# A change to a kernel

A Trainium2 kernel in raw Bass. Each change is traced through the code before it is run; then its result is given, and at the end why.

## The inputs

From the reference program:

~~~python
D_MODEL = 1024
BATCH = 1
SEQ = 256
DEPTH = 2
N_A_LAYERS = DEPTH // 2
N_B_LAYERS = DEPTH - N_A_LAYERS
D_FF = 4 * D_MODEL
NORM_EPS = 1e-6
CHUNK = 128
SGU_WIDTH = D_MODEL
SGU_GROUPS = 8
SGU_GROUP_DIM = SGU_WIDTH // SGU_GROUPS
N_HEADS = 16
N_KV_HEADS = 4
HEADS_PER_GROUP = N_HEADS // N_KV_HEADS
HEAD_DIM = D_MODEL // N_HEADS
CMP_BLOCK = 32
CMP_STRIDE = 16
CMP_HIDDEN = 4 * HEAD_DIM
SEL_BLOCK = 64
N_SELECT = 16
WINDOW = 512
Q_BLOCK = 16
N_BRANCH = 3
FORCE_SCORE = 1e4
DEPTH_2 = 1
GRID_W = 64
CTX_LEN = 256
D_MIX = D_MODEL
GLA_WIDTH = D_MIX // 2
GLA_HEADS = 4
GLA_DV = GLA_WIDTH // GLA_HEADS
GLA_DK = GLA_DV // 2
GLA_QK = GLA_HEADS * GLA_DK
GLA_LOWRANK = 16
GLA_TAU = 16.0
GLA_CHUNK = 64
SC_WIDTH = D_MIX - GLA_WIDTH
D_FF_2 = 2816
EPS = 1e-6
COL_K = 0
COL_V = COL_K + GLA_QK
COL_AF = COL_V + GLA_WIDTH
COL_AB = COL_AF + GLA_LOWRANK
COL_Q = COL_AB + GLA_LOWRANK
COL_OG = COL_Q + GLA_QK
COL_SB = COL_OG + GLA_WIDTH
COL_SC = COL_SB + SC_WIDTH
def setup_inputs(seed=0):
    out = dict(first_inputs(seed))
    for name, value in second_inputs(seed + 1).items():
        if name != "x":
            out[name + "_2"] = value
    return out
def setup_inputs(seed=0):
    import zlib
    import numpy as np
    out = dict(_drawn_inputs(seed))
    spreads = {}
    factors = {'a_ln_b': 3.484,
     'cmp_b1': 5.343,
     'cmp_b2': 3.077,
     'ctx_2': 3.372,
     'b_ada_2': 4.681,
     'g_post_mix_2': 3.356,
     'g_post_ffn_2': 3.361,
     'b_af_2': 5.338,
     'b_ab_2': 5.387,
     'g_head_2': 8.0,
     'b_sc_2': 32.502,
     'b_cf_2': 8.0}
    for name, (base, spread) in spreads.items():
        noise = np.random.default_rng([zlib.crc32(name.encode()), seed]).standard_normal(out[name].shape)
        drawn = base * np.exp(spread * noise) if base else spread * noise
        out[name] = jnp.asarray(drawn.astype(out[name].dtype))
    for name, factor in factors.items():
        out[name] = (out[name] * factor).astype(out[name].dtype)
    return out
~~~

## The kernel

This version passes the check below. Parts that the changes do not touch are left out, as marked.

~~~python
import concourse.bass as bass
from concourse import mybir
F32 = mybir.dt.float32
F32R = mybir.dt.float32r
BF16 = mybir.dt.bfloat16
I8 = mybir.dt.int8
ALU = mybir.AluOpType
ACT = mybir.ActivationFunctionType
AX = mybir.AxisListType
P = 128
T = 256
D = 1024
KT = D // P
# ... lines 14 to 23 left out
X_BANKS = (4, 5, 0, 1)
STAGES = ["x", "gmlp", "ffn0", "attn", "ffn1", "gla", "ffn2"]
class Plan:
# ... lines 27 to 31 left out
        self.bank = []
# ... lines 33 to 57 left out
    def last_use(self, bank, before=None):
        n = len(self.bank) if before is None else before
# ... lines 60 to 64 left out
def build(nc, I, out, upto="ffn2"):
# ... lines 66 to 72 left out
    S0X, S0, G0A, S0B, S1, G0B, SKV, G1A, S2X, S1B, S2, G1B, G2A, S2B, G2B = range(15)
# ... lines 74 to 76 left out
    CHUNKS = [4 if b in TWO_TILES or b in (S2X, S2) else 8 for b in range(15)]
    FIRST = [sum(CHUNKS[:b]) for b in range(16)]
    PE_BATCHES = (S0X, S0, G0A, S0B, S2X, S2, G2B)
    TURNED_WITH = {G0B: S1, G1A: SKV, S2B: G2A}
# ... lines 81 to 85 left out
    def row_tile(b, i):
        return i + 4 if b == S2 else i
# ... lines 88 to 130 left out
    FF_ENDS = {0: {6: G0B, 14: G1A}, 1: {2: G1B, 14: S2B}}
# ... lines 132 to 205 left out
    def sb(name, shape, dt=F32, off=None):
# ... lines 207 to 210 left out
        return nc.alloc_sbuf_tensor_at(name, shape, dt, offset=take(size) if off is None else off)
# ... lines 212 to 216 left out
    hcat = sb("hcat", [P, KT, 2, T], F32R, take(16384 + H_PLACE) + H_PLACE)
    hh, hl = hcat[:, :, 0, :], hcat[:, :, 1, :]
    oK = take(16384 + H_PLACE)
    gcat = sb("gcat", [P, KT, 2, T], F32R, oK + H_PLACE)
    gh, gl = gcat[:, :, 0, :], gcat[:, :, 1, :]
    oS = take(24576)
    yg = sb("yg", [P, 2, D], F32, oS)
    diag2 = sb("diag2", [P, 2, KT, P], F32R, oS)
    diag2_gla = sb("diag2_gla", [P, 2, KT, P], F32R, oS + 4096)
    diag2_att = sb("diag2_att", [P, 2, KT, P], F32R, oK + 8192)
    t32 = sb("t32", [P, KT, T], F32, oS + 8192)
    h32 = sb("h32", [P, KT, T], F32, oS + 16384)
    gain = sb("gain", [P, D], F32, oS + 16384)
    junk = [t32[:, 2 * i:2 * i + 2, :].rearrange("p k t -> p (k t)") for i in range(4)]
# ... lines 231 to 241 left out
    mod = sb("mod", [P, 16, 16])
    coef = sb("coef", [P, 14, KT])
    coef2 = sb("coef2", [P, 2, KT], F32R)
    csil = sb("csil", [P, 24])
    cpad = sb("cpad", [P, 2, KT, 32])
# ... lines 247 to 284 left out
    u_fm = rK("u_fm", [P, KT, T])
# ... lines 286 to 317 left out
    qT = sb("qT", [P, KT, T], F32, oK)
# ... lines 319 to 378 left out
    banks = nc.alloc_psum_tensor("bank", [P, 8 * 512], F32)
    ps = [banks[:, 512 * i:512 * i + 512] for i in range(8)]
    def four(buf, slot):
        return buf[:, slot, 0:1024].rearrange("p (k a c) -> p k a c", a=4, c=32)
    def four_times(buf, slot):
        return four(buf, slot)[:, :, 0:1, :].broadcast_to([P, KT, 4, 32])
# ... lines 385 to 403 left out
    (A_N0, G_N1, A_N2, G_N3, A_KV, A_N4, G_N5, A_N6, G_N7, A_N8, A_N9, G_N10, A_N11, G_N12) = range(14)
    COEFS = {S0: (A_N0, C_NORM[0][0]), G0A: (G_N1, C_NORM[0][1]), S0B: (A_N2, C_NORM[0][2]), G0B: (G_N3, C_NORM[0][3]),
             S1: (A_N4, C_NORM[1][0]), SKV: (A_KV, C_KVN), G1A: (G_N5, C_NORM[1][1]), S1B: (A_N6, C_NORM[1][2]),
             G1B: (G_N7, C_NORM[1][3]), S2: (A_N8, C_PREMIX), CTX: (A_N9, C_PREMIX), G2A: (G_N10, C_POSTMIX),
             S2B: (A_N11, C_PREFFN), G2B: (G_N12, C_POSTFFN)}
# ... lines 409 to 415 left out
    s_sqx, s_xd, s_xT = sem("x_squares"), sem("norm_diagonal"), sem("x_normed_and_transposed")
    s_xn = sem("second_tile_normed")
    s_t, s_hh, s_h = sem("modulated"), sem("h_hi_ready"), sem("h_ready")
# ... lines 419 to 461 left out
    def part(qt, br):
        return slice(PART[qt, br], PART[qt, br] + P * (qt + 1))
# ... lines 464 to 497 left out
    with block:
# ... lines 499 to 502 left out
        def _(sp):
# ... lines 504 to 532 left out
            for i in range(4):
# ... lines 534 to 537 left out
                tt, n = i // 2, slice(512 * (i % 2), 512 * (i % 2) + 512)
# ... lines 539 to 541 left out
        def _(act):
# ... lines 543 to 624 left out
            def end_of_stage(u, m, late=None):
# ... lines 626 to 629 left out
                if late is not None:
# ... lines 631 to 637 left out
            def modulate(o, c, shift, transposed, banks=X_BANKS, kts=range(KT)):
                act.wait_ge(s_mod, mods_done(S0X if shift == S0 and kts[0] == 0 else S2 if shift == CTX else shift))
                for kt in kts:
# ... lines 641 to 644 left out
                    act.activation(t32[:, kt, :], ps[banks[kt // 2]][:, T * (kt % 2):T * (kt % 2) + T], ACT.Identity,
                                   scale=coef[:, c, kt:kt + 1], bias=mod[:, shift, kt:kt + 1])\
                       .then_inc(s_t, 1)
# ... lines 648 to 652 left out
            modulate(0, A_N0, S0, (s_xT, 0), kts=range(4))
# ... lines 654 to 656 left out
            modulate(0, A_N0, S0, (s_xT, 0), kts=range(4, 8))
            splits(4)
            if has("gmlp"):
# ... lines 660 to 685 left out
                end_of_stage(U_GMLP, M_AO[3], S0B)
            def ffn(f, u):
# ... lines 688 to 700 left out
                for c in range(16):
# ... lines 702 to 705 left out
                    if ends_at(f, c - 1) is not None:
# ... lines 707 to 735 left out
            if has("ffn0"):
                modulate(1, A_N2, S0B, (s_xT, 4))
                splits(M_FF[0] + 3)
                ffn(0, U_FF0)
            if has("attn"):
                modulate(2, A_KV, SKV, (s_xT, 8))
                splits(M_KC + 3)
                modulate(3, A_N4, S1, (s_xT, 8))
# ... lines 744 to 813 left out
                def high(p):
# ... lines 815 to 817 left out
                    act.activation(hh[:, p, :].rearrange("p (t n) -> p t n", t=2), turned(p), ACT.Copy).then_inc(s_oev, 1)
# ... lines 819 to 836 left out
                ada_row(S1B)
# ... lines 838 to 841 left out
            if has("ffn1"):
                modulate(4, A_N6, S1B, (s_xT, 12))
                splits(M_FF[1] + 3)
                ada_row(S2)
                ffn(1, U_FF1)
            if has("gla"):
                modulate(6, A_N8, S2, (s_xT, 16))
# ... lines 849 to 940 left out
                def rsqrt_guess(pair):
                    q = slice(2 * pair, 2 * pair + 2)
# ... lines 943 to 955 left out
            if has("ffn2"):
                modulate(7, A_N11, S2B, (s_xT, 20))
# ... lines 958 to 987 left out
        def _(dve):
# ... lines 989 to 1002 left out
            def lo_half(m, i):
                if i == 0:
                    dve.wait_ge(s_hi, m + 1)
                n = slice(1024 * i, 1024 * i + 1024)
# ... lines 1007 to 1009 left out
            def mac(a):
# ... lines 1011 to 1015 left out
                if i == 0:
                    before = max([v for v in range(b) if not on_pe(v) and (v in GATES) == (b in GATES)], default=None)
                    if before is not None:
# ... lines 1019 to 1022 left out
                if b in GATES:
                    w0, w1 = (raw[:, n % RAW, 1024 * k:1024 * k + 1024] for k in range(2))
                    s0, s1 = (csil[:, c0 + 2 * i + k:c0 + 2 * i + k + 1] for k in range(2))
                    if i:
                        link(dve.scalar_tensor_tensor(out=to[:, :], in0=w0, scalar=s0, in1=to[:, :], op0=ALU.mult, op1=ALU.add))
                    else:
                        link(dve.tensor_scalar(to[:, :], w0, s0, None, ALU.mult))
                    ins = dve.scalar_tensor_tensor(out=to[:, :], in0=w1, scalar=s1, in1=to[:, :], op0=ALU.mult, op1=ALU.add)
                else:
                    w, s = raw[:, n % RAW, :], csil[:, c0 + i:c0 + i + 1]
                    if i:
                        ins = dve.scalar_tensor_tensor(out=to[:, :], in0=w, scalar=s, in1=to[:, :], op0=ALU.mult, op1=ALU.add)
                    else:
                        ins = dve.tensor_scalar(to[:, :], w, s, None, ALU.mult)
                ins.then_inc(s_mac, 1)
                macs[0] += 1
            def splits(upto_m):
                while split_next[0] < min(upto_m, NM):
                    n = next_load[0]
                    if pl.kind[n] == "M":
                        lo(pl.order[n])
                        split_next[0] += 1
                    elif not on_pe(pl.ab[pl.order[n]]):
                        mac(pl.order[n])
                    next_load[0] += 1
            n_v = [0]
            def first_half(sums, tt):
                n_v[0] += 1
                dve.tensor_scalar(sv[:, 0, tt:tt + 1], sums[:, tt, 0:1], 0.25 / D, 0.25 * EPS, ALU.mult, ALU.add).then_inc(s_v, 1)
                dve.wait_ge(s_v, n_v[0])
            def rsqrt(sums, tt):
                t = slice(tt, tt + 1)
                v, q, r = sv[:, 1, t], sv[:, 2, t], root[:, t]
                link(dve.scalar_tensor_tensor(out=v, in0=sums[:, tt, 1:2], scalar=0.25 / D, in1=sv[:, 0, t], op0=ALU.mult, op1=ALU.add))
                dve.wait_ge(s_root, n_v[0])
                link(dve.scalar_tensor_tensor(out=q, in0=r, scalar=r, in1=v, op0=ALU.mult, op1=ALU.add))
                link(dve.reciprocal(q, q))
                return r, q
            def norm_tile(e, tt):
# ... lines 1062 to 1069 stand in the diff
                    dve.wait_ge(s_xT, 4 * e)
                dve.tensor_scalar(xd[:, tt, :], ident[:, :], r, q, ALU.mult, ALU.mult).then_inc(s_xd, 1)
            def half_of_x(e, tt):
                dve.wait_ge(s_sqx, 4 * e + 2 * tt + 1)
                first_half(ssx, tt)
            def norm_x(e):
                for tt in range(2):
                    half_of_x(e, tt)
                    norm_tile(e, tt)
            def update_x(u, e=None, between=None, late=None):
                def times_gain(i):
                    dve.wait_ge(s_sqy, 4 * u + i + 1)
                    if i < 2:
                        dve.wait_ge(s_gain, 2 * u + i + 1)
                    n = slice(512 * (i % 2), 512 * (i % 2) + 512)
                    dve.tensor_tensor(yg[:, i // 2, n], ps[i][:, :], gain[:, n], ALU.mult).then_inc(s_yg, 1)
                def half_of_y(tt):
                    dve.wait_ge(s_sqy, 4 * u + 2 * tt + 1)
                    first_half(ssy, tt)
                def norm_of_y(tt):
                    dve.wait_ge(s_sqy, 4 * u + 2 * tt + 2)
                    r, q = rsqrt(ssy, tt)
                    link(dve.tensor_tensor(rsy[:, tt:tt + 1], r, q, ALU.mult))
                def add(i):
                    dve.wait_ge(s_yg, 4 * u + i + 1)
                    tt, n = i // 2, slice(512 * (i % 2), 512 * (i % 2) + 512)
                    dve.scalar_tensor_tensor(out=x[:, tt, n], in0=yg[:, tt, n], scalar=rsy[:, tt:tt + 1], in1=x[:, tt, n],
                                             op0=ALU.mult, op1=ALU.add).then_inc(s_x, 1)
                for tt in range(2):
                    half_of_y(tt)
                    times_gain(2 * tt)
                    times_gain(2 * tt + 1)
                    norm_of_y(tt)
                    add(2 * tt)
                    add(2 * tt + 1)
                    if e is not None:
                        half_of_x(e, tt)
                        norm_tile(e, tt)
                    if tt and late is not None:
                        mods(late)
# ... lines 1110 to 1122 stand in the diff
            def gain_diag(u, c):
                if u:
                    dve.wait_ge(s_x, 4 * u)
                link(dve.tensor_copy(coef2[:, 0, :], coef[:, c, :]))
                link(dve.tensor_tensor(coef2[:, 1, :], coef[:, c, :], coef2[:, 0, :], ALU.subtract))
                for half in range(2):
                    k4 = slice(4 * half, 4 * half + 4)
                    for part_ in range(2):
                        ins = dve.tensor_tensor(gain_diagonal(u)[:, part_, k4, :],
                                                ident[:, :].rearrange("p (a n) -> p a n", a=1).broadcast_to([P, 4, P]),
                                                coef2[:, part_, k4].rearrange("p (k a) -> p k a", a=1).broadcast_to([P, 4, P]), ALU.mult)
                    ins.then_inc(s_diag, 1)
            def coefs(b):
                c, g = COEFS[b]
                if b in GATES:
                    return dve.tensor_tensor(coef[:, c, :], mod[:, b, 0:8], vec[:, g:g + 8], ALU.mult)
                return dve.scalar_tensor_tensor(out=coef[:, c, :], in0=mod[:, b, 8:16], scalar=1.0, in1=vec[:, g:g + 8],
                                                op0=ALU.add, op1=ALU.mult)
            def mods(b):
                mod_sum(b)
                if b != S2X:
                    mod_coef(b)
            def mod_sum(b):
                dve.wait_ge(s_col, b + 1)
                if b in (S0X, S0):
                    q = slice(4 * (b == S0), 4 * (b == S0) + 4)
                    half = lambda a: a.rearrange("p (g n) -> p g n", n=8)[:, :, q]
                    dve.tensor_tensor(half(mod[:, S0, :]), ada_sums(b), half(vec[:, BIAS[b]:BIAS[b] + 16]), ALU.add).then_inc(s_read, 1)
# ... lines 1151 to 1154 left out
                to = S2 if b == S2X else b
                if to == S2:
                    dve.tensor_tensor(grid(mod[:, CTX, 0:n]), ada_sums(b, 1), bias if b == S2X else grid(mod[:, CTX, 0:n]), ALU.add)
                dve.tensor_tensor(grid(mod[:, to, 0:n]), ada_sums(b), grid(mod[:, S2, 0:n]) if b == S2 else bias, ALU.add)\
                   .then_inc(s_read, 1)
            def mod_coef(b):
                dve.wait_ge(s_read, b + 1)
                if b in (S0X, S0):
                    q = slice(4 * (b == S0), 4 * (b == S0) + 4)
                    c, g = COEFS[S0]
                    dve.scalar_tensor_tensor(out=coef[:, c, q], in0=mod[:, S0, 8 + q.start:8 + q.stop], scalar=1.0,
                                             in1=vec[:, g + q.start:g + q.stop], op0=ALU.add, op1=ALU.mult).then_inc(s_mod, 1)
                    dve.wait_ge(s_mod, mods_done(b))
                    return
                if b == S2:
# ... lines 1170 to 1181 left out
            dve.tensor_tensor(sel2[:, :], marks[:, 0:2, 0], marks[:, 2:4, 0], ALU.add).then_inc(s_sel, 1)
# ... lines 1183 to 1193 left out
            split_h(0, hh, hl, range(4))
            splits(2)
            mods(S0)
            split_h(0, hh, hl, range(4, 8))
# ... lines 1198 to 1203 left out
            if has("gmlp"):
# ... lines 1205 to 1211 left out
                link(dve.tensor_scalar(lr[:, 2, :], mv[:, :, 1], EPS, None, ALU.add))
# ... lines 1213 to 1218 left out
                link(dve.scalar_tensor_tensor(out=lr[:, 2, :], in0=lr[:, 3, :], scalar=1.5, in1=lr[:, 1, :], op0=ALU.add, op1=ALU.mult))
                for tt in range(2):
                    link(dve.tensor_scalar(v_tm[:, tt, :], v_tm[:, tt, :], mv[:, tt, 0:1], lr[:, 2, tt:tt + 1], ALU.subtract, ALU.mult))
                for tt in range(2):
                    link(dve.tensor_tensor(v_tm[:, tt, :], v_tm[:, tt, :], lng[:, :], ALU.mult))
                    dve.tensor_tensor(v_tm[:, tt, :], v_tm[:, tt, :], lnb[:, :], ALU.add).then_inc(s_vn, 1)
# ... lines 1225 to 1232 left out
                for b in range(4):
                    dve.wait_ge(s_mix, b + 1)
                    bias = bs_b[:, 2 * b:2 * b + 2, :].rearrange("p g (a t) -> p g a t", a=1).broadcast_to([P, 2, 2, P])
                    q = slice(2 * b, 2 * b + 2)
                    link(dve.tensor_tensor(t32[:, q, :].rearrange("p g (a t) -> p g a t", a=2),
                                           ps[4 + b % 3][:, :].rearrange("p (g a t) -> p g a t", g=2, a=2), bias, ALU.add))
                    link(dve.tensor_tensor(h32[:, q, :], t32[:, q, :], u_fm[:, q, :], ALU.mult))
                    link(dve.tensor_copy(hh[:, q, :], h32[:, q, :]))
                    dve.tensor_tensor(hl[:, q, :], h32[:, q, :], hh[:, q, :], ALU.subtract).then_inc(s_oa, 1)
# ... lines 1242 to 1247 left out
            def ffn(f, u, gain_of):
# ... lines 1249 to 1258 left out
                for c in range(16):
                    epi(c)
                    splits(m0 + min(2 * c + 4, 33))
                    if ends_at(f, c - 2) is not None:
                        for b in together(ends_at(f, c - 2)):
                            mods(b)
                    if c == 0 and f == 1:
                        mods(S2)
                    if c == 5 and f == 1 and has("gla"):
                        dve.wait_ge(s_sqc, 4)
                        link(dve.tensor_scalar(sv[:, 1, :], ssc[:, :, 0], 0.25 / D, 0.25 * EPS, ALU.mult, ALU.add))
                        link(dve.scalar_tensor_tensor(out=sv[:, 1, :], in0=ssc[:, :, 1], scalar=0.25 / D, in1=sv[:, 1, :],
                                                      op0=ALU.mult, op1=ALU.add))
                        n_v[0] += 1
                        dve.tensor_copy(sv[:, 0, :], sv[:, 1, :]).then_inc(s_v, 1)
                    if c == 7 and f == 1 and has("gla"):
                        dve.wait_ge(s_root, n_v[0])
                        link(dve.tensor_tensor(sv[:, 2, :], root[:, :], root[:, :], ALU.mult))
                        link(dve.tensor_tensor(sv[:, 2, :], sv[:, 2, :], sv[:, 1, :], ALU.add))
                        link(dve.reciprocal(sv[:, 2, :], sv[:, 2, :]))
                        for tt in range(2):
                            dve.tensor_scalar(ctx_tm[:, tt, :], ctx_tm[:, tt, :], root[:, tt:tt + 1], sv[:, 2, tt:tt + 1], ALU.mult, ALU.mult).then_inc(s_cn, 1)
                    if c in CTX_STEPS and f == 1 and has("gla"):
                        b = CTX_STEPS.index(c)
                        split_h(5, gh, gl, range(2 * b, 2 * b + 2))
                    if c == 12:
                        if f == 1 and has("gla"):
                            dve.wait_ge(s_cT, 4)
                        gain_diag(u, gain_of)
                    if c == 13 and f == 1 and has("gla"):
                        dve.wait_ge(s_wab, 128)
                        link(dve.tensor_copy(wab2[:, :], wab[:, :]))
                        dve.tensor_tensor(wab2[64:96, :], wab[64:96, :], wab2[64:96, :], ALU.subtract)
                        dve.scalar_tensor_tensor(out=wab2[96:98, :], in0=wab2[96:98, :], scalar=ident[96:98, 97:98], in1=wab[96:98, :],
# ... lines 1293 to 1304 stand in the diff
                mods(S2X)
                def compress(j):
                    dve.wait_ge(s_bsh[j], 64)
                    if j:
                        dve.wait_ge(s_mm, M_VW + 1)
                    high, low = (bw[j][:, 16 * WIN * i:16 * WIN * i + 16 * WIN].rearrange("p (i w) -> p i w", w=WIN) for i in range(2))
                    for half in range(2):
                        src = bsh[j][:, :, 16 * half:16 * half + 240].rearrange("p g (c i two) -> p i g c two", c=NC, two=2)[:, :, :, :, 0]
                        pos = vec[:, C_POS + 16 * j + 8 * half:C_POS + 16 * j + 8 * half + 8]
                        pos = pos.rearrange("p (i a b) -> p i a b", a=1, b=1).broadcast_to([P, 8, NG, NC])
                        link(dve.tensor_tensor(blk[:, 8 * half:8 * half + 8, :, :], src, pos, ALU.add))
                    b60 = blk[:, :, :, :].rearrange("p i g c -> p i (g c)")
                    link(dve.tensor_copy(high, b60))
                    dve.tensor_copy(bw[j][:, 32 * WIN:32 * WIN + P - WIN], one1[:, 0:P - WIN])
                    dve.tensor_tensor(low, b60, high, ALU.subtract).then_inc(s_blk, 1)
                    dve.wait_ge(s_blk, j + 1)
                compress(0)
                splits(M_Q[0] + 1)
                compress(1)
                splits(M_Q[2] + 1)
                dve.wait_ge(s_aw, 96)
                dve.wait_ge(s_w2, 1)
                link(dve.memset(kc[:, :, NC:NCP], 0.0))
                dve.tensor_scalar(kc[:, :, 0:NC], ps[0][:, 0:60].rearrange("p (g c) -> p g c", g=NG), b2k[:, 0:1], None, ALU.add)\
                   .then_inc(s_kv, 1)
                bias = b2v[0:64, :].rearrange("p (a n) -> p a n", a=1).broadcast_to([64, NG, HD])
                dve.tensor_tensor(vcs[0:64, :, 0:HD], ps[1][0:64, 0:256].rearrange("p (g n) -> p g n", g=NG), bias, ALU.add)\
# ... lines 1332 to 1337 left out
                def scores_out(h):
                    p, hp = h // 2, h % 2
                    if hp == 0:
# ... lines 1341 to 1344 left out
                        for i in range(2):
                            ins = dve.tensor_tensor(c_[:, i, :, :], cmp_psum[:, i, :, :], cmm[:, :, :], ALU.add)
# ... lines 1347 to 1351 left out
                    for qt in range(2):
                        for br in range(2):
                            c = 2 * qt + br
                            ins = dve.tensor_tensor_reduce(pp[p % 2][:, hp, part(qt, br)], score_psum(hp, qt, br),
                                                           cmask[:, P * (1 - qt):T], 1.0, -3e38, ALU.add, ALU.max,
# ... lines 1357 to 1369 left out
                def branches(p):
# ... lines 1371 to 1373 left out
                    link(dve.tensor_tensor(flat(osum), om4[:, :, 0, :], om4[:, :, 1, :], ALU.add))
                    if p >= 2:
                        dve.wait_ge(s_oT, p - 1)
                    dve.tensor_tensor(flat(o_tm[:, p % 2, :, :, :]), flat(osum), om4[:, :, 2, :], ALU.add).then_inc(s_osum, 1)
                def low(p):
                    dve.wait_ge(s_oev, p + 1)
                    r_ = lambda a: a[:, p, :].rearrange("p (t n) -> p t n", t=2)
                    dve.tensor_tensor(r_(hl), turned(p), r_(hh), ALU.subtract).then_inc(s_oh, 1)
                scores_out(0)
                scores_out(1)
                dve.wait_ge(s_gexp, 1)
                link(dve.tensor_scalar(gate[:, :, :], gate[:, :, :], 1.0, None, ALU.add))
                link(dve.reciprocal(gate[:, :, :], gate[:, :, :]))
                g_ = gate[:, :, :].rearrange("p t (h n) -> p t h n", n=3)[:, :, :, 0]
                link(dve.tensor_tensor(g_, g_, cm01[:, :, 0:1].broadcast_to([P, 2, NH]), ALU.mult))
                splits(M_BO[1] + 1)
                for p in range(NPAIR):
                    if p:
                        gated(p - 1)
                        branches(p - 1)
                    if p + 1 < NPAIR:
                        scores_out(2 * p + 2)
                        scores_out(2 * p + 3)
                    if p >= 2:
                        low(p - 2)
                dve.wait_ge(s_T, NH - 2)
                gain_diag(U_ATT, G_N5)
                splits(M_BO[2] + 1)
                gated(NPAIR - 1)
                branches(NPAIR - 1)
                low(NPAIR - 2)
                low(NPAIR - 1)
# ... lines 1406 to 1417 stand in the diff
                    dve.tensor_tensor(a[32:64, :], ps[pl.bank[pl.um[M_AL] + n]][32:64, 0:T], a[32:64, :], ALU.subtract).then_inc(s_allo, 1)
                splits(M_Q2 + 1)
                lt = [wc[:, 0, :], wc[:, 1, :], bx[:, 0:2, :].rearrange("p k t -> p (k t)"),
                      bx[:, 2:4, :].rearrange("p k t -> p (k t)")]
                gt = [gc[:, 0, :], gc[:, 1, :], gx[:, 0:2, :].rearrange("p k t -> p (k t)"),
                      gx[:, 2:4, :].rearrange("p k t -> p (k t)")]
                for b in range(4):
                    dve.wait_ge(s_la, b + 1)
                    dve.scalar_tensor_tensor(out=gt[b], in0=ps[b][:, :], scalar=0.0, in1=lt[b], op0=ALU.min, op1=ALU.subtract)\
                       .then_inc(s_g, 1)
                dve.wait_ge(s_g, 4)
                link(dve.memset(bx[:, 2:4, 0:1], 0.0))
                for j in range(4):
                    n = T if j < 2 else T - 1
                    ins = dve.tensor_tensor_scan(bx[:, j, T - n:T], one1[:, 0:n], gx[:, j, 0:n], 0.0, ALU.mult, ALU.add)
                link(ins)
                link(dve.tensor_tensor(tot[:, :], bx[:, 2:4, T - 1], gx[:, 2:4, T - 1], ALU.add))
                dve.tensor_scalar(tot[:, :], tot[:, :], 1.0 / 16, None, ALU.mult).then_inc(s_B, 1)
                splits(M_SC[0] + 1)
                for tt in range(2):
                    dve.wait_ge(s_wc, tt + 1)
                    w_ = wc[:, tt, :].rearrange("p (f n) -> p f n", f=2)
                    ins = dve.tensor_tensor(w_, w_, kctx[:, tt:tt + 1, :].broadcast_to([P, 2, T]), ALU.mult)
                ins.then_inc(s_kd, 1)
                splits(M_SC[1] + 1)
                def operands(l):
# ... lines 1444 to 1457 left out
                def conv(step):
                    if step < 3:
                        dve.wait_ge(s_cva, 1)
                        w, to, frm = ((0, slice(1, 64), slice(0, 63)), (2, slice(0, 63), slice(1, 64)))[step - 1]
                        for k in range(4):
                            ins = dve.scalar_tensor_tensor(out=row(sct, k)[:, :, to], in0=row(ct, k)[:, :, frm], scalar=tap(w, k),
                                                           in1=row(sct, k)[:, :, to], op0=ALU.mult, op1=ALU.add)
# ... lines 1465 to 1499 left out
                def gated_heads(pair):
                    q = slice(2 * pair, 2 * pair + 2)
                    dve.wait_ge(s_o2, pair + 1)
                    dve.scalar_tensor_tensor(out=o4[:, q, :], in0=o_banks(pair), scalar=vec[:, C_GH:C_GH + 1], in1=og[:, q, :],
                                             op0=ALU.mult, op1=ALU.mult).then_inc(s_og, 1)
                def variances(pair):
                    dve.wait_ge(s_l4, pair + 1)
                    dve.tensor_scalar(v4[:, 2 * pair:2 * pair + 2, :], ps[MS_BANKS[pair]][:, :].rearrange("p (k t) -> p k t", k=2),
                                      D / P, EPS, ALU.mult, ALU.add).then_inc(s_msr, 1)
                def normed_heads(pair):
                    q = slice(2 * pair, 2 * pair + 2)
                    r_, n_, v_, o_ = (a[:, q, :] for a in (r4, n4, v4, o4))
                    dve.wait_ge(s_r4, pair + 1)
                    link(dve.tensor_tensor(n_, r_, r_, ALU.mult))
                    dve.wait_ge(s_msr, pair + 1)
                    link(dve.scalar_tensor_tensor(out=n_, in0=n_, scalar=-0.5, in1=v_, op0=ALU.mult, op1=ALU.mult))
                    link(dve.scalar_tensor_tensor(out=r_, in0=n_, scalar=1.5, in1=r_, op0=ALU.add, op1=ALU.mult))
                    dve.wait_ge(s_og, pair + 1)
                    link(dve.tensor_tensor(o_, o_, r_, ALU.mult))
                    link(dve.tensor_copy(hh[:, q, :], o_))
                    dve.tensor_tensor(hl[:, q, :], o_, hh[:, q, :], ALU.subtract).then_inc(s_gs, 1)
                dve.wait_ge(s_mid, pl.um[M_OG[1]] + 1)
                gated_heads(0)
                gated_heads(1)
                variances(0)
                normed_heads(0)
                variances(1)
                normed_heads(1)
# ... lines 1528 to 1534 stand in the diff
                HROW, WROW = T // 64, 64
                def conv_epi(c):
                    dve.wait_ge(s_ue, c + 1)
                    for n, (dr, dc) in enumerate(TAPS):
                        to = (slice(max(0, -dr), HROW - max(0, dr)), slice(max(0, -dc), WROW - max(0, dc)))
                        frm = (slice(max(0, dr), HROW - max(0, -dr)), slice(max(0, dc), WROW - max(0, -dc)))
                        for k in range(2):
                            grid = lambda a: a[:, k, :].rearrange("p (r w) -> p r w", w=WROW)
                            w_ = C_WCF + 22 * (3 * (dr + 1) + dc + 1) + 2 * c + k
                            y = grid(cvt)[:, to[0], to[1]]
                            ins = dve.scalar_tensor_tensor(out=y, in0=grid(ut)[:, frm[0], frm[1]], scalar=vec[:, w_:w_ + 1], in1=y,
                                                           op0=ALU.mult, op1=ALU.add)
                        ins.then_inc(s_tap, 1)
                        dve.wait_ge(s_tap, 8 * c + n + 1)
                        if n == 3 and c + 1 < CF:
                            splits(M_UP[c + 1] + 1)
                    if c + 1 < CF:
                        splits(M_GA[c + 1] + 1)
                    else:
                        lo_half(M_DN[c], 0)
                    dve.wait_ge(s_mm, M_GA[c] + 1)
                    dve.wait_ge(s_sil, c + 1)
                    if c:
                        dve.wait_ge(s_cact, c)
                    dve.tensor_tensor(fa[:, :, :], sl[:, :, :], ps[4 + c % 2][:, :].rearrange("p (k t) -> p k t", t=T), ALU.mult)\
                       .then_inc(s_fa, 1)
# ... lines 1561 to 1574 left out
        def _(pe):
# ... lines 1576 to 1605 left out
                                           acc[v in GATES][:, 512 * g:512 * g + 512], start=n == 0,
                                           stop=n == len(all_) - 1 or g >= 2, skip_group_check=True)
                    mm.then_inc(s_sum, len(all_))
            def ada_cols(b):
                pe.wait_ge(s_row, b + 1)
                for n in range(4):
                    if added_by_selector(b):
                        mm = pe.matmul(ps[ADA_BANK][:, 2 * n:2 * n + 2], stage[:, P * n:P * n + P], sel2[:, :], start=True, stop=True)
                    else:
                        mm = pe.transpose(ps[ADA_BANK][:, P * n:P * n + P], stage[:, P * n:P * n + P], ident[:, :])
                mm.then_inc(s_col, len(together(b)))
            def gain_row(u, half):
                pe.wait_ge(s_diag, 2 * u + half + 1)
                if half and GAIN_BANKS[u][0] == GAIN_BANKS[u][1]:
                    pe.wait_ge(s_gain, 2 * u + 1)
                for part_ in range(2):
                    d_ = gain_diagonal(u)[:, part_, 4 * half:4 * half + 4, :].rearrange("p k n -> p (k n)")
                    mm = pe.matmul(ps[GAIN_BANKS[u][half]][:, :], oner[:, :], d_, start=part_ == 0, stop=part_ == 1)
                mm.then_inc(s_gmm, 1)
            def keep_warm(n, bank):
                for _ in range(n):
                    pe.matmul(ps[bank][:, :], zb[:, 0:P], zb[:, :], start=True, stop=True)
            def x_transposes(e, tt, kts=range(KT)):
                if not e or not tt:
                    pe.wait_ge(s_xd, e + 2 if e else tt + 1)
                for kt in kts:
# ... lines 1632 to 1639 stand in the diff
                    if tt and kt % 2:
                        mm.then_inc(s_xT, 1)
            def dummies(e):
                pe.wait_ge(s_gain, 2 * e)
                keep_warm(WARM_BOUNDARY, 6)
            def boundary(e, meanwhile=dummies, first=lambda: None):
                first()
                x_transposes(e, 0)
                meanwhile(e)
                x_transposes(e, 1)
            def ctx_transposes(b):
                if b:
                    pe.wait_ge(s_t, 8 * 5 + 2 * b)
                else:
                    pe.wait_ge(s_cn, 2)
                    ada_bank_free(G2A)
                for kt in (2 * b, 2 * b + 1):
                    for tt in range(2):
                        c0 = T * (kt % 2) + P * tt
                        mm = pe.transpose(ps[ADA_BANK][:, c0:c0 + P], ctx_tm[:, tt, kt * P:kt * P + P], ident[:, :])
                mm.then_inc(s_cT, 1)
            def w_of(m, kts=KT):
                w = pl.width[m] // kts
                v = slice(0, pl.width[m])
                return (whi[:, m % SPL, v].rearrange("p (k n) -> p k n", n=w),
                        wlo[:, m % SPL, v].rearrange("p (k n) -> p k n", n=w))
            def feature_major(m, bank, ah, al, between=None):
                wh, wl = w_of(m)
                for nt in range(wh.shape[2] // P):
                    if nt and between is not None:
                        between()
                    dst = bank[:, T * nt:T * nt + T]
                    n = slice(nt * P, nt * P + P)
                    for kt in range(KT):
                        pe.matmul(dst, wh[:, kt, n], ah[:, kt, :], start=kt == 0, stop=False)
                        pe.matmul(dst, wh[:, kt, n], al[:, kt, :], start=False, stop=False)
                        mm = pe.matmul(dst, wl[:, kt, n], ah[:, kt, :], start=False, stop=kt == KT - 1)
                return mm
            def token_major(m, bank, ah, al, between=None):
                wh, wl = w_of(m)
                w = wh.shape[2]
                for tt in range(2):
                    dst = bank[:, w * tt:w * tt + w]
                    t = slice(tt * P, tt * P + P)
                    for kt in range(KT):
                        if tt and kt == 3 and between is not None:
# ... lines 1686 to 1688 left out
                        mm = pe.matmul(dst, al[:, kt, t], wh[:, kt, :], start=False, stop=kt == KT - 1)
                return mm
            def first_product(m, bank, ah, al, o, tm=False):
                wh, wl = w_of(m)
                for kt in range(KT):
                    pe.wait_ge(s_hh, 8 * o + kt + 1)
                    for i in range(2):
                        dst, s = bank[:, T * i:T * i + T], slice(P * i, P * i + P)
# ... lines 1697 to 1703 left out
                    for i in range(2):
                        dst, s = bank[:, T * i:T * i + T], slice(P * i, P * i + P)
# ... lines 1706 to 1713 left out
            def linear_mid(m, ah, al, tm=False, o=None, between=None):
# ... lines 1715 to 1718 left out
                if o is not None:
# ... lines 1720 to 1725 left out
            def tile_onto_y(m, ah, al, t, first=False):
                wh, wl = w_of(m, 2)
                s, n = slice(P * t, P * t + P), [slice(0, 512), slice(512, 1024)]
# ... lines 1729 to 1735 left out
            def last_tile_onto_y(m, ah, al, t):
                wh, wl = w_of(m, 2)
                s = slice(P * t, P * t + P)
                for half in range(2):
                    n = slice(512 * half, 512 * half + 512)
# ... lines 1741 to 1765 left out
            def h_rows(k0):
                return (lambda k, s: hh[:, k0 + k, s]), (lambda k, s: hl[:, k0 + k, s])
            def ffn(f, o, u, meanwhile=dummies, first=lambda: None):
                m0, c0 = M_FF[f], 16 * f
                u0 = pl.um[m0]
                def ff_in(c, o=None):
                    linear_mid(m0 + (2 * c - 1 if c else 0), hh, hl, o=o)
# ... lines 1773 to 1778 left out
                if f == 1:
                    ada_cols(S2)
                for c in range(15):
# ... lines 1782 to 1784 left out
                    if ends_at(f, c - 1) is not None:
# ... lines 1786 to 1791 left out
                    if c < 14:
                        rows_onto_y(m0 + 2 * c + 2, *squares(c), first=c == 0)
                        ada_chunks(FF_ADA[f][c])
                        if ends_at(f, c - 1) is not None:
                            ada_cols(ends_at(f, c - 1))
                def squares_ready():
                    pe.wait_ge(s_fact, c0 + 16)
                    if f == 1 and has("gla"):
                        pe.wait_ge(s_t, 8 * 6)
# ... lines 1801 to 1829 left out
            def v_tile(j, tt, ready=None, between=None):
                m, r = M_V[j], j // 2
                wh, wl = w_of(m, 4)
                dst, t = ps[V_BANKS[j % 2][tt]][:, :], slice(tt * P, tt * P + P)
                for k in range(4):
                    kt = 4 * r + k
                    if k == 1 and between is not None:
                        between()
                    if ready:
                        pe.wait_ge(s_hh, kt + 1)
                    pe.matmul(dst, hh[:, kt, t], wh[:, k, :], start=kt == 0, stop=False, skip_group_check=True)
                    if ready:
                        pe.wait_ge(s_h, kt + 1)
                    pe.matmul(dst, hl[:, kt, t], wh[:, k, :], start=False, stop=False, skip_group_check=True)
                if ready:
                    split_ready(m)
                for k in range(4):
                    kt = 4 * r + k
                    mm = pe.matmul(dst, hh[:, kt, t], wl[:, k, :], start=False, stop=kt == KT - 1, skip_group_check=True)
                if tt:
                    mm.then_inc(s_mm, 1)
            if has("gmlp"):
                pe.wait_ge(s_vec, 2)
                for j in range(4):
# ... lines 1854 to 1859 left out
                    if j == 1:
                        pe.wait_ge(s_t, 4)
# ... lines 1862 to 1871 left out
                for j in range(4):
                    if j < 3:
                        ada_chunks(1)
                    linear_mid(M_U[j], hh, hl, between=(lambda: ada_chunks(2)) if j == 3 else None)
# ... lines 1876 to 1908 left out
            if has("ffn0"):
                ffn(0, 1, U_FF0, lambda e: ada_cols(S0B), lambda: ada_chunks(3))
            if has("attn"):
                boundary(2, lambda e: ada_chunks(4))
                linear_mid(M_KC, gh, gl, o=2)
                for m, t in ((M_VC, 2), (M_KS, 4)):
                    pe.wait_ge(s_t, 8 * 3 + t)
                    linear_mid(m, gh, gl)
                ada_cols(S2X)
                linear_mid(M_KW, gh, gl)
                for m in (M_VS, M_VW):
                    linear_mid(m, gh, gl, tm=True)
                pe.wait_ge(s_h, 8 * 4)
                linear_mid(M_Q[0], hh, hl)
# ... lines 1923 to 1935 left out
                linear_mid(M_Q[1], hh, hl)
# ... lines 1937 to 1945 left out
                for kt in range(KT):
                    dst = ps[pl.bank[u]][0:48, 0:T]
                    pe.matmul(dst, wh[:, kt, :], hh[:, kt, :], start=kt == 0, stop=False)
                    pe.matmul(dst, wh[:, kt, :], hl[:, kt, :], start=False, stop=False)
                    mm = pe.matmul(dst, wl[:, kt, :], hh[:, kt, :], start=False, stop=kt == KT - 1)
# ... lines 1951 to 1961 left out
                linear_mid(M_Q[2], hh, hl)
# ... lines 1963 to 1968 left out
                def scores(p):
# ... lines 1970 to 1974 left out
                    for keys in (0, 1):
                        for qt in range(2):
                            for hp in range(2):
                                b = slice(64 * hp, 64 * hp + 64)
# ... lines 1979 to 2010 left out
                def values(h):
# ... lines 2012 to 2020 left out
                    for qt in range(2):
                        k = slice(32 * qt, 32 * qt + NC)
                        mm = pe.matmul(o_psum(qt, h, 0), pts[k, hp, 384:512], vcs[k, g, :], start=True, stop=True)
                    mm.then_inc(s_O, 1)
                chunks[0] = FIRST[S2]
                scores(0)
                linear_mid(M_Q[3], hh, hl)
                for p in range(NPAIR):
# ... lines 2029 to 2038 left out
                    if p == 0:
                        pe.wait_ge(s_mid, pl.um[M_Q[3]] + 1)
                        ada_bank_free(S1B)
# ... lines 2042 to 2053 left out
                ada_sum(S1B)
# ... lines 2055 to 2058 left out
                end_of_y(M_BO[2], h_rows(4), h_rows(6), last_heads, lambda: ada_cols(S1B))
            if has("ffn1"):
                ffn(1, 4, U_FF1, lambda e: ada_chunks(4))
            if has("gla"):
# ... lines 2063 to 2066 left out
                token_major(M_K2, ps[pl.bank[pl.um[M_K2]]], gh, gl, lambda: x_transposes(4, 1))
                ada_bank_free(G2B)
                first_product(M_K2, ps[pl.bank[pl.um[M_K2] + 1]], hh, hl, 6).then_inc(s_mm, 1)
                def linear_two(m, tm):
                    split_ready(m)
                    for i, (ah, al_, t_) in enumerate(((hh, hl, tm[0]), (gh, gl, tm[1]))):
# ... lines 2073 to 2080 left out
                def values_of(u, ah, al_, token_tile):
                    for j in range(2):
                        split_ready(M_V2[j])
                        wh, wl = w_of(M_V2[j], 4)
                        for tt in range(2):
# ... lines 2086 to 2089 left out
                            dst, t = ps[pl.bank[u + tt]][:, :], slice(P * tt, P * tt + P)
                            for k in range(4):
# ... lines 2092 to 2094 left out
                                mm = pe.matmul(dst, al_[:, kt, t], wh[:, k, :], start=False, stop=kt == KT - 1)
# ... lines 2096 to 2105 left out
                values_of(V2_CTX, gh, gl, context_tile)
# ... lines 2107 to 2115 left out
                values_of(V2_X, hh, hl, own_tile)
# ... lines 2117 to 2125 left out
                linear_mid(M_Q2, hh, hl)
# ... lines 2127 to 2136 left out
                def level(n):
# ... lines 2138 to 2146 left out
                    for jt in range(2):
                        it = 1 - jt if n == 1 else jt
                        for h in range(GHD):
                            b = slice(64 * (h % 2), 64 * (h % 2) + 64)
# ... lines 2151 to 2154 left out
                for m, levels in ((M_SC[0], (0, 1)), (M_SC[1], (2, 3)), (M_SX[0], (4,)), (M_SX[1], (5,)), (M_SB[0], (6,)),
                                  (M_SB[1], (7, 8)), (M_OG[0], ())):
                    linear_mid(m, hh, hl)
# ... lines 2158 to 2161 left out
                linear_mid(M_OG[1], hh, hl)
# ... lines 2163 to 2165 left out
                for pair in range(GHD // 2):
                    o_of = lambda h: ps[O_BANKS[pair] + h % 2][:, 0:T]
                    for f in range(2):
                        for h in (2 * pair, 2 * pair + 1):
                            b = slice(64 * (h % 2), 64 * (h % 2) + 64)
# ... lines 2171 to 2199 left out
            if has("ffn2"):
# ... lines 2201 to 2205 left out
                def up(m, bank, o=None):
                    split_ready(m)
                    if o is None:
                        feature_major(m, ps[bank], hh, hl).then_inc(s_mm, 1)
                    else:
                        first_product(m, ps[bank], hh, hl, o).then_inc(s_mm, 1)
# ... lines 2212 to 2238 left out
        def _(pool):
# ... lines 2240 to 2270 left out
            if has("gla"):
# ... lines 2272 to 2295 left out
                for l in range(8):
# ... lines 2297 to 2306 left out
                    left, right = slice(0, s), slice(s, 2 * s)
# ... lines 2308 to 2339 left out
~~~

## The check

Each version is built for the chip and then run in the instruction-level simulator with its race detector on. The run must end, and the outputs must be finite and agree with the reference within bounds. A version can fail by a data race, a semaphore race, a deadlock, NaN or inf, wrong values, a read of memory that it has not written, or a refusal by the build. The simulator fills memory that was never written with NaN and refuses most reads of bytes that still belong to an earlier tile. The race detector takes semaphore waits and drains, with what follows from them, as order. Queue order serves between TensorE's matmuls and transposes, except in the row-tile case below; on another engine it does not order a compute instruction's write after an earlier compute instruction's read, whatever the distance. It also counts as data races, when nothing orders them, two engines on one PSUM bank and 32-partition quadrant, reads included; two matmuls from different row tiles of one tiling mode into one bank and quadrant; and two Pool instructions in which different Q7 cores both read or both write the same 16 partitions, the cores being counted from each operand's start partition. A wait on an engine's compute instruction covers its earlier compute instructions. Most reads of SBUF or PSUM bytes last written under another tensor's name are refused, padding included.

## Change 1, to the kernel above

~~~diff
--- before.py
+++ after.py
@@ -1062,8 +1062,7 @@
                 dve.wait_ge(s_sqx, 4 * e + 2 * tt + 2)
                 r, q = rsqrt(ssx, tt)
                 if e and tt:
-                    for i in range(2):
-                        n = slice(512 * i, 512 * i + 512)
+                    for n in (slice(0, 256), slice(256, 512), slice(512, 1024)):
                         dve.tensor_scalar(yg[:, 1, n], x[:, 1, n], r, q, ALU.mult, ALU.mult).then_inc(s_xn, 1)
                     return
                 if e:
@@ -1110,13 +1109,22 @@
                     if between is not None:
                         for b in together(between):
                             (mod_coef if tt else mod_sum)(b)
-            def split_h(o, dh, dl, kts=range(KT)):
+            def split_h(o, dh, dl, kts=range(KT), straight=None):
                 def low(kt):
+                    if straight is not None:
+                        dve.wait_ge(s_t, 8 * o + kt + 1)
                     dve.wait_ge(s_hh, 8 * o + kt + 1)
                     dve.tensor_tensor(dl[:, kt, :], t32[:, kt, :], dh[:, kt, :], ALU.subtract).then_inc(s_h, 1)
                 for kt in kts:
-                    dve.wait_ge(s_t, 8 * o + kt + 1)
-                    dve.tensor_copy(dh[:, kt, :], t32[:, kt, :]).then_inc(s_hh, 1)
+                    if straight is not None:
+                        c, shift, e = straight
+                        if kt % 2 == 0:
+                            dve.wait_ge(s_xT, 4 * e + kt // 2 + 1)
+                        dve.tensor_scalar(dh[:, kt, :], ps[X_BANKS[kt // 2]][:, T * (kt % 2):T * (kt % 2) + T],
+                                          coef[:, c, kt:kt + 1], mod[:, shift, kt:kt + 1], ALU.mult, ALU.add).then_inc(s_hh, 1)
+                    else:
+                        dve.wait_ge(s_t, 8 * o + kt + 1)
+                        dve.tensor_copy(dh[:, kt, :], t32[:, kt, :]).then_inc(s_hh, 1)
                     if kt > kts[0]:
                         low(kt - 1)
                 low(kts[-1])
@@ -1293,12 +1301,12 @@
                                                  op0=ALU.mult, op1=ALU.subtract).then_inc(s_wab2, 1)
             if has("ffn0"):
                 update_x(U_GMLP, 1, late=S0B)
-                split_h(1, hh, hl)
+                split_h(1, hh, hl, straight=(A_N2, S0B, 1))
                 splits(M_FF[0] + 3)
                 ffn(0, U_FF0, G_N3)
             if has("attn"):
                 update_x(U_FF0, 2, G1A)
-                split_h(2, gh, gl)
+                split_h(2, gh, gl, straight=(A_KV, SKV, 2))
                 splits(M_KC + 3)
                 split_h(3, hh, hl)
                 splits(M_VW + 1)
@@ -1406,12 +1414,12 @@
                 splits(M_BO[3] + 2)
             if has("ffn1"):
                 update_x(U_ATT, 3, S1B)
-                split_h(4, hh, hl)
+                split_h(4, hh, hl, straight=(A_N6, S1B, 3))
                 splits(M_FF[1] + 3)
                 ffn(1, U_FF1, G_N7)
             if has("gla"):
                 update_x(U_FF1, 4, S2B)
-                split_h(6, hh, hl)
+                split_h(6, hh, hl, straight=(A_N8, S2, 4))
                 splits(M_V2[0] + 1)
                 for n, a in enumerate((alx, alc)):
                     dve.wait_ge(s_mid, pl.um[M_AL] + n + 1)
@@ -1528,7 +1536,7 @@
                 splits(M_WO[3] + 2)
             if has("ffn2"):
                 update_x(U_GLA, 5)
-                split_h(7, hh, hl)
+                split_h(7, hh, hl, straight=(A_N11, S2B, 5))
                 splits(M_UP[0] + 3)
                 mods(G2B)
                 TAPS = [(dr, dc) for dr in (-1, 0, 1) for dc in (-1, 0, 1) if (dr, dc) != (0, 0)]
@@ -1632,8 +1640,8 @@
                     c0 = T * (kt % 2) + P * tt
                     dst, n = ps[X_BANKS[kt // 2]][:, c0:c0 + P], slice(kt * P, kt * P + P)
                     if e and tt:
-                        if kt % 4 == 0:
-                            pe.wait_ge(s_xn, 2 * (e - 1) + kt // 4 + 1)
+                        if kt in (0, 2, 4):
+                            pe.wait_ge(s_xn, 3 * (e - 1) + kt // 2 + 1)
                         mm = pe.transpose(dst, yg[:, 1, n], ident[:, :])
                     else:
                         mm = pe.matmul(dst, x[:, tt, n], xd[:, tt, :], start=True, stop=True)
~~~

### Trace

1. The diff, hunk by hunk.
 - `norm_tile`, case `e and tt`: the write of `yg[:, 1, :]` goes from two pieces of 512 to pieces 256, 256, 512, each incrementing `s_xn`.
 - `split_h`: new parameter `straight=(c, shift, e)`. With it, `dh[:, kt, :]` is computed by VectorE from PSUM `ps[X_BANKS[kt // 2]]` with scalars from `coef` and `mod`, after a wait on `s_xT`; the wait on `s_t` moves into `low`.
 - `update_x` callers for ffn0, attn (o=2), ffn1, gla (o=6) and ffn2: `straight` is passed with (A_N2, S0B, 1), (A_KV, SKV, 2), (A_N6, S1B, 3), (A_N8, S2, 4), (A_N11, S2B, 5).
 - `x_transposes`: TensorE waits on `s_xn` at kt 0, 2, 4 with value `3 * (e - 1) + kt // 2 + 1`.

2. The `s_xn` count. Boundary e=1 gives increments 1, 2, 3; TensorE waits 0+0+1=1 at kt=0, 0+1+1=2 at kt=2, 0+2+1=3 at kt=4. For e=3 the increments are 7, 8, 9 and the waits are 7, 8, 9. For e=5 they are 13, 14, 15 on both sides. Columns: kt 0 and 1 read `yg[:, 1, 0:256]`, the first piece; kt 2 and 3 read 256:512, the second; kt 4 to 7 read 512:1024, the third. Each read is preceded by its piece. No other use of `s_xn` is printed. This place holds.

3. Operands of the new VectorE instruction. `tensor_scalar(dh[:, kt, :], ps[...][:, T * (kt % 2):...], coef[:, c, kt:kt + 1], mod[:, shift, kt:kt + 1], ALU.mult, ALU.add)`: one tensor input, in PSUM, float32, 256 columns; output in SBUF of type F32R, as `tensor_copy` wrote before; two pointer scalars of one dtype. All partition starts are 0. The formula is the same as `act.activation(..., ACT.Identity, scale=coef..., bias=mod...)`, so `dh` is the rounding of nearly the same value, and `dl` subtracts `dh` from `t32`, which absorbs any small difference. The operands are legal and the values stay right.

4. The scalars. `coef` and `mod` are written by VectorE in `mod_sum` and `mod_coef`. For S0B, `update_x(U_GMLP, 1, late=S0B)` runs `mods(late)` in the tt=1 trip, just before `split_h`. The instruction that writes `coef` in `mod_coef` for such a b, and any wait after it, are among the lines left out. In the S0X/S0 branch the code does wait on `s_mod` after the write. The printed lines do not settle this for the other blocks, so it is left open.

5. Writing `dh` early. Does the write to `hh` overtake an earlier matmul that reads it? For o=1 and kt=0 the wait is `s_xT >= 5`. That increment stands on a TensorE matmul of boundary 1, issued after all earlier readers of `hh` in that queue. TensorE matmuls complete in program order, and a wait covers earlier instructions of the engine. The removed `s_t` wait rested on the same `s_xT`. For o=2 the target is `gh`, with the same reasoning for TensorE readers. This closes.

6. `low(kt)` with `straight`: waits `s_t >= 8o+kt+1`, then `s_hh >= 8o+kt+1`, then reads `t32[:, kt, :]` written by ScalarE and `dh`. For o=1, kt=0: s_t 9 and s_hh 9. For kt=7: 16 and 16. `s_h` follows both. ScalarE needs no VectorE increment that stands behind this wait, as far as printed: `modulate` waits on `s_mod` and on the `s_xT` value named in its arguments. No cycle appears.

7. The PSUM banks. Question: who else reads `ps[X_BANKS[kt // 2]]` at that time? X_BANKS is (4, 5, 0, 1). For o=1, ScalarE runs `modulate(1, A_N2, S0B, (s_xT, 4))`, whose instruction reads `ps[banks[kt // 2]][:, T * (kt % 2):T * (kt % 2) + T]`, the default banks being X_BANKS. So for kt=0 ScalarE reads bank 4, columns 0:256, on all 128 partitions, and increments `s_t` to 9. VectorE, after `s_xT >= 5`, reads the same bank 4, columns 0:256, on all 128 partitions. Before the change VectorE read only `t32`, in SBUF, and never touched bank 4 here.

8. Is one of these two reads ordered after the other? VectorE at kt=0 waits only on `s_xT`, a TensorE increment; the wait on `s_t >= 9` is inside `low(0)`, which is called at kt=1 after the second `tensor_scalar` has been issued. So ScalarE first is not enforced. Could ScalarE wait for VectorE in the omitted lines of `modulate` (641 to 644)? The diff does not change them. In the passing version, `s_hh` for kt was incremented only after `dve.wait_ge(s_t, 8 * o + kt + 1)`, so a ScalarE wait for that kt's `s_hh` would have hung. Any earlier VectorE increment those lines wait for precedes this `tensor_scalar` and so cannot cover it. Neither order exists.

9. A middle and a last trip. At kt=2, o=1, VectorE waits `s_xT >= 6` and reads bank 5; it has passed `low(0)`, thus s_t 9, while ScalarE's reads of bank 5 for kt=2 and 3 give s_t 11 and 12. At kt=7 VectorE has passed `low(5)`, s_t 14, and reads bank 1, while ScalarE's reads for kt=6 and 7 give 15 and 16. The pair is unordered in every trip. The same happens for o=2, 4, 6 and 7.

10. What the rule says. The Trainium skill's PSUM page states that two different engines on one bank and 32-partition quadrant at once raise PSUM_COLLISION, a ScalarE read with a VectorE read included, with wrong data in the readers. The check counts the same pair as a data race, reads included. Disjoint columns would not help, and here the columns are even identical.

11. Weighing. The `s_xn` renumbering matches, the operands are legal, the `dh` write is covered by `s_xT`, and no deadlock appears. The unordered pair of reads on bank 4, first met at boundary 1 before ffn0, follows from the waits on every schedule. The open point on `coef` would also be a data race if it were one. The forecast is a data race: a PSUM bank conflict between `modulate` and the new `tensor_scalar` in `split_h`.

Verdict before the run: it fails with a data race (chance of passing: 4 in 100).

### Result

The version failed with a data race.

~~~text
PsumBankConflict: PSUM bank conflict (core 0): DVE READ(bank) and the earlier Activation READ(bank) both use PSUM bank 4, partitions 0-31, and nothing orders them: the earlier instruction is Activation instruction #80 and engine DVE is only synchronized with Activation instructions through #79.
Prior Instruction I-808 : ACT Activation wait:S[h_ready]>=1 out=[dt.float32@t32_59_set:[[2048, 128], [1, 256]]] in=[dt.float32@bank_set+2048:[[4096, 128], [1, 256]], dt.float32@mod_70_set+48:[[256, 128], [1, 1]], dt.float32@coef_71_set+16:[[112, 128], [1, 1]], 0] func=ActivationFunctionType.Identity  update:S[modulated]++1
Current Instruction I-2515 : DVE TensorScalarPtr wait:S[x_normed_and_transposed]>=5 out=[dt.float32r@hcat_53_set:[[4096, 128], [1, 256]]] in=[dt.float32@bank_set+2048:[[4096, 128], [1, 256]], dt.float32@coef_71_set+16:[[112, 128], [1, 1]], dt.float32@mod_70_set+48:[[256, 128], [1, 1]]] op0=AluOpType.mult reverse0=False op1=AluOpType.add reverse1=False apply_transpose=False is_tensor_scalar_addr=False is_scalar_tensor_tensor=False is_tensor_tensor_scan=False negate_second_output=False  update:S[h_hi_ready]++1
~~~

## Trying a fix

Step 8 found it: Activation I-808 (#80) and DVE I-2515, waiting only for `s_xT` 5, read bank 4 unordered. ScalarE should wait for `s_hh` of both of a bank's column halves. Step 4's open coefficient write likely also needs an `s_mod` wait.

~~~diff
--- before.py
+++ after.py
@@ -643,4 +643,6 @@
                     if o:
                         act.wait_ge(s_h, 8 * (o - 1) + kt + 1)
+                    if o in (1, 2, 4, 6, 7):
+                        act.wait_ge(s_hh, 8 * o + 2 * (kt // 2) + 2)
                     act.activation(t32[:, kt, :], ps[banks[kt // 2]][:, T * (kt % 2):T * (kt % 2) + T], ACT.Identity,
                                    scale=coef[:, c, kt:kt + 1], bias=mod[:, shift, kt:kt + 1])\
@@ -1116,4 +1118,6 @@
                     dve.wait_ge(s_hh, 8 * o + kt + 1)
                     dve.tensor_tensor(dl[:, kt, :], t32[:, kt, :], dh[:, kt, :], ALU.subtract).then_inc(s_h, 1)
+                if straight is not None:
+                    dve.wait_ge(s_mod, mods_done(straight[1]))
                 for kt in kts:
                     if straight is not None:
~~~

For `o=1`, ScalarE waits for `s_hh` 10 before bank 4; VectorE issues both reads before `low(0)` waits for `s_t` 9, so no cycle appears. Later PSUM writes released by `s_t` also follow VectorE's reads, and `modulate(3)` follows `modulate(2)`. The `s_mod` target is the one ScalarE already needs. The main risk is a left-out consumer that took `s_hh` as proof of ScalarE's read. Chance of passing: 82 in 100.

The patched version passed the check.

The run confirms that the patched version passes the simulator's check, on no chip. The `s_hh` wait cures the race and keeps VectorE's direct write of `dh`. It gives up the overlap of the two engines on a bank: ScalarE's fill of `t32` now follows both of VectorE's reads there. The `s_mod` wait rests on a guess at left-out lines and was not tested alone, so its need is unproven. No other place to mend is printed.

## Why change 1 failed

The rule that decides the case is in the check and in the Trainium skill's PSUM page: two engines on one bank and quadrant must be ordered, read against read included. Before the change VectorE took `t32` from SBUF, after a wait on `s_t`, and did not read the bank here.

The PSUM page measures wrong data and status 1004 for colliding ScalarE and VectorE reads. On a chip the readers would mostly get wrong data whenever the two overlap, which they can, since both follow the same transposes; this was not run.

The trace in hindsight. The forecast of a data race was right. Steps 7 and 8 decided it, and the message names exactly that pair.

Step 8 argued about left-out lines of `modulate`. The wait printed with ScalarE's instruction, `h_ready` >= 1, fits that argument: an earlier VectorE increment meets it. The `s_xn` renumbering of step 2 stays in the patched version, so it is sound under the check. The doubt of step 4 about `coef` is settled neither by the message nor by the pass: the patched version keeps VectorE's read of `coef` and puts a wait on `s_mod` before it, and no run left that wait out with the bank race cured.

To carry over. When an operand moves from an SBUF copy to a PSUM bank that another engine also reads or writes in the same 32-partition quadrant, as ScalarE does here to make the copy, check that the two engines' accesses to the bank are ordered. A shared wait on the TensorE producer orders neither read after the other.
